# A change to a kernel

A Trainium2 kernel in raw Bass. Each change is traced through the code before it is run; then its result is given, and at the end why.

## The inputs

From the reference program:

~~~python
D_MODEL = 1024
BATCH = 1
SEQ = 256
DEPTH = 1
A_HEADS = 8
A_HEAD_DIM = 64
A_WIDTH = A_HEADS * A_HEAD_DIM
MOBA_BLOCK = 256
MOBA_TOPK = 3
MOBA_Q_CHUNK = 32
B_HEADS = 8
B_NOPE = 64
B_ROPE = 32
B_V = 64
B_WIDTH = B_HEADS * B_V
Q_LORA = 256
KV_LORA = 128
MLA_Q_BLOCK = 128
PEER_HEADS = 8
PEER_NKEYS = 128
PEER_EXPERTS = PEER_NKEYS * PEER_NKEYS
PEER_HALF = 128
PEER_QDIM = 2 * PEER_HALF
PEER_TOPK = 16
PEER_TOKEN_CHUNK = 128
ROPE_THETA = 10000.0
RMS_EPS = 1e-6
IN_WIDTHS = (A_WIDTH, A_WIDTH, A_WIDTH, Q_LORA, KV_LORA, B_ROPE, D_MODEL, D_MODEL)
IN_TOTAL = 3 * A_WIDTH + Q_LORA + KV_LORA + B_ROPE + 2 * D_MODEL
DEPTH_2 = 2
PLE_DIM = 256
N_EVEN = (DEPTH_2 + 1) // 2
N_ODD = DEPTH_2 // 2
A_WIDTH_2 = D_MODEL // 2
A_GROUPS = 4
A_GROUP_DIM = A_WIDTH_2 // A_GROUPS
A_CHUNK = 128
B_HEADS_2 = 4
B_HEAD_DIM = (D_MODEL // 2) // B_HEADS_2
B_WIDTH_2 = B_HEADS_2 * B_HEAD_DIM
B_CONV = 4
B_CHUNK = 64
C_HEADS = 8
C_HEAD_DIM = D_MODEL // (2 * C_HEADS)
Q_BLOCK = 128
def setup_inputs(seed=0):
    out = dict(first_inputs(seed))
    for name, value in second_inputs(seed + 1).items():
        if name != "x":
            out[name + "_2"] = value
    return out
def setup_inputs(seed=0):
    import zlib
    import numpy as np
    out = dict(_drawn_inputs(seed))
    spreads = {}
    factors = {'mix_norm_g': 7.725,
     'q_norm_g': 8.0,
     'kv_norm_g': 8.0,
     'ffn_norm_g': 26.08,
     'gmlp_v_gain_2': 3.643,
     'gdn_a_log_2': 3.092,
     'attn_q_gain_2': 2.991,
     'attn_k_gain_2': 3.301,
     'diff_lambda_2': 5.582,
     'ln_ple_2': 5.002}
    for name, (base, spread) in spreads.items():
        noise = np.random.default_rng([zlib.crc32(name.encode()), seed]).standard_normal(out[name].shape)
        drawn = base * np.exp(spread * noise) if base else spread * noise
        out[name] = __import__('jax').numpy.asarray(drawn.astype(out[name].dtype))
    for name, factor in factors.items():
        out[name] = (out[name] * factor).astype(out[name].dtype)
    return out
~~~

## The kernel

This version passes the check below. Parts that the changes do not touch are left out, as marked.

~~~python
from contextlib import ExitStack
import math
import numpy as np
import concourse.bass as bass
from concourse import mybir
F32 = mybir.dt.float32
F32R = mybir.dt.float32r
BF16 = mybir.dt.bfloat16
U32 = mybir.dt.uint32
I32 = mybir.dt.int32
ACT = mybir.ActivationFunctionType
ALU = mybir.AluOpType
AX_X = mybir.AxisListType.X
P = 128
SEQ, D = 256, 1024
NT = SEQ // P
KD = D // P
# ... lines 18 to 25 left out
PE_H, NKEYS, TOPK = 8, 128, 16
# ... lines 27 to 38 left out
T_START, T_QUERY, T_EXPERTS, T_EVEN, T_MLP, T_PLE, T_ODD = 0, 1, 2, 3, (4, 7), (5, 8), 6
R_START, R_QUERY, R_LAST, R_EVEN, R_MLP, R_PLE, R_ODD = 0, 1, 2, 3, (4, 7), (5, 8), 6
# ... lines 41 to 102 left out
PLAN, FIRST = chunk_plan()
# ... lines 104 to 106 left out
HALF = NKEYS // 2
QUAD = 4
STEPS = SEQ // QUAD
LOOPED = HALF - 4
# ... lines 111 to 167 left out
def program(nc, ins, out):
    ctx = ExitStack()
    with ctx:
# ... lines 171 to 174 left out
        def sem(name):
            name = SHARED.get(name, (name, 0))[0]
            if name not in sems:
                sems[name] = ctx.enter_context(nc.semaphore(name))
            return sems[name]
        def upto(name, value):
            return value + SHARED.get(name, (name, 0))[1]
        KB = 1024
        BIG, HT, MISC = 48 * KB, 176 * KB, 192 * KB
# ... lines 184 to 186 left out
        hT_hi = at("hT_hi", HT, [P, KD, SEQ], F32R)
        hT_lo = at("hT_lo", HT + 8 * KB, [P, KD, SEQ], F32R)
# ... lines 189 to 194 left out
        ident = small("ident", [P, P])
# ... lines 196 to 203 left out
        hot2 = small("hot2", [P, 2, 4, NKEYS])
# ... lines 205 to 207 left out
        hot1 = small("hot1", [P, 2, 4, NKEYS])
# ... lines 209 to 219 left out
        rstd = small("rstd", [P, 2])
# ... lines 221 to 236 left out
        assert base + misc_at[0] <= nc.sbuf_usable_end, misc_at[0]
        r12 = sum1[:, 0, :]
        rsq = sum1[:, 1, :]
        def big(name, kb, shape, dtype=F32):
# ... lines 241 to 247 stand in the diff
        GA = big("GA", 16, [P, NT, D])
        GB = big("GB", 24, [P, NT, D])
        QR = big("QR", 32, [P, NT, 16, 64])
        QTA = big("QTA", 40, [P, 8, SEQ])
# ... lines 252 to 268 left out
        M = big("M", 0, [P, NT, D])
        cT_hi = big("cT_hi", 98, [P, 3, SEQ], F32R)
        cT_lo = big("cT_lo", 101, [P, 3, SEQ], F32R)
        act_e = big("act_e", 0, [P, NKEYS, SEQ])
        QPT = big("QPT", 64, [P, 16, SEQ])
        KST = big("KST", 80, [P, 16, NKEYS])
        SC = big("SC", 88, [P, NT, 16, NKEYS])
        tk_s2 = big("tk_s2", 104, [P, 256])
        tk_v = big("tk_v", 105, [P, NT, 16, TOPK])
        tk_i = big("tk_i", 107, [P, NT, 16, TOPK], U32)
# ... lines 279 to 288 left out
        XB = at("XB", HT + 4 * KB, [P, NT, D])
        rows = big("rows", 0, [P, R_ALL])
        hq_hi = big("hq_hi", 0, [P, KD, SEQ], F32R)
        hq_lo = big("hq_lo", 8, [P, KD, SEQ], F32R)
# ... lines 293 to 295 left out
        UV = big("UV", 21, [P, NT, D])
# ... lines 297 to 331 left out
        OC = big("OC", 37, [P, NT, D])
        decATm = big("decATm", 113, [P, NT, G_H, P])
        decN = big("decN", 9, [P, NT, G_H, P])
        Q1 = big("Q1", 9, [P, NT, D])
        K1 = big("K1", 17, [P, NT, D])
        V1 = big("V1", 25, [P, NT, D])
# ... lines 338 to 342 left out
        O1 = big("O1", 73, [P, NT, D])
        SQ = big("SQ", 81, [P, NT, D])
# ... lines 345 to 350 left out
        G2 = big("G2", 81, [P, NT, D])
        x_dram = ins["x"].rearrange("(t p) d -> p t d", p=P)
        out_dram = out.rearrange("(t p) d -> p t d", p=P)
        x_spill = nc.dram_tensor("x_spill", [P, NT * D], F32).ap()
        acc = [ctx.enter_context(nc.psum_tensor(f"acc{i}", [P, 512], F32)) for i in range(4)]
        col = [ctx.enter_context(nc.psum_tensor(f"col{i}", [P, 512], F32)) for i in range(2)]
        mb = [ctx.enter_context(nc.psum_tensor(f"mb{i}", [P, 512], F32)) for i in range(2)]
        norm_banks = [col[0], col[1], mb[0], mb[1]]
        H_q = [mb[i][:, 0:SEQ] for i in range(2)]
        solve_banks = [col[1]] + acc + [col[0]]
# ... lines 361 to 371 stand in the diff
        def have_rstd(eng, which, t=NT - 1):
            eng.wait_ge(sem("rstd"), NT * which + t + 1)
        iota_ps = acc[0][:, 0:P]
        first_ps = acc[0][:, P:P + SEQ]
        index_ps = acc[1]
# ... lines 377 to 385 left out
        def src_of(j):
            name, kind, b, c0, width = PLAN[j]
            if kind == "col":
                return ins[name][b]
            if kind == "pair":
                return ins[name][2 * b * P:(2 * b + 2) * P, c0:c0 + 512].rearrange(
                    "(k p) c -> p k c", p=P)
            return ins[name][b * P:(b + 1) * P, c0:c0 + width]
# ... lines 394 to 416 left out
        def _(sp):
            sp.dma_start(X[:, 0, :], x_dram[:, 0, :]).then_inc(sem("x0_in"), 16)
            sp.dma_start(cols[:, :], ins["cols"]).then_inc(sem("cols_in"), 16)
            def load(j, src=None, i=0):
                s = j % RING
                use = j // RING + i
                if j >= RING:
                    sp.wait_ge(sem(f"hi{s}"), upto(f"hi{s}", use))
                    sp.wait_ge(sem(f"lo{s}"), upto(f"lo{s}", use))
# ... lines 426 to 429 left out
                sp.dma_start(dst, src_of(j) if src is None else src).then_inc(sem(f"raw{s}"), 16)
            j = 0
            while j < len(PLAN):
                if j == RING:
# ... lines 434 to 443 stand in the diff
                    sp.dma_start(XB[:, :, :], x_spill).then_inc(sem("x_back"), 16)
                    sp.wait_ge(sem("gate"), STEPS)
                    sp.dma_start(WST[:, :, :], ins["gmlp_w"]).then_inc(sem("wst_in"), 16)
                    sp.wait_ge(sem("W_lo"), ROWS_OVER)
                    sp.dma_start(rows[:, :], ins["rows"].to_broadcast([P, R_ALL])).then_inc(
                        sem("rows_in"), 16)
                if j in LOOPS:
                    with sp.Fori(0, LOOPS[j]) as i:
                        for q in range(4):
                            name, kind, b = PLAN[j + q][:3]
                            n = i * (PLAN[j + 4 + q][2] - b) + b
                            src = ins[name][n] if kind == "col" else ins[name][bass.ds(n * P, P), :]
# ... lines 456 to 460 left out
            for b in range(4):
                t, c = b // 2, slice((b % 2) * 512, (b % 2 + 1) * 512)
                sp.wait_ge(sem("x_ple1"), upto("x_ple1", b + 1))
                sp.dma_start(out_dram[:, t, c], X[:, t, c]).then_inc(sem("stored"), 16)
            sp.wait_ge(sem("stored"), 64)
            sp.wait_ge(sem("x_spilled"), 16)
        @block.tensor
        def _(pe):
            mm = nc.tensor.matmul
# ... lines 470 to 472 left out
            def row_chunk(j, i, hi, lo, first, last, freed=None, second_half=None, order=range(NT),
# ... lines 474 to 479 left out
                for i, (t, n) in enumerate(turns):
# ... lines 481 to 488 left out
                    mm(o, hi(t), w_hi[:, s, a:b], start=first, stop=False)
                    mm(o, hi(t), w_lo[:, s, a:b], start=False, stop=False)
                    m = mm(o, lo(t), w_hi[:, s, a:b], start=False, stop=last)
# ... lines 492 to 494 left out
            def row_group(g, freed, hi=None, lo=None, blocks=None, norm=None, before=None,
                          stream=None, last_by_half=False, **chunk):
                j0 = FIRST[g]
                hi = hi or (lambda k: lambda t: hT_hi[:, k, t * P:(t + 1) * P])
                lo = lo or (lambda k: lambda t: hT_lo[:, k, t * P:(t + 1) * P])
                count = last_of[g] - j0 + 1
                for k in range(count):
                    b = k if blocks is None else blocks[k]
                    if norm is not None:
                        block_in(norm, k)
# ... lines 505 to 510 left out
            def col_chunk(j, i, bank, norm=None, hi=hT_hi, lo=hT_lo):
                s = j % RING
                chunk_in(j, i)
                wh = w_hi[:, s, :].rearrange("p (k n) -> p k n", k=KD)
                wl = w_lo[:, s, :].rearrange("p (k n) -> p k n", k=KD)
                o = col[bank][:, 0:SEQ]
                for k in range(KD):
                    if norm is not None:
                        block_in(norm, k)
# ... lines 520 to 523 left out
            def turn_part(turn, src, t, b):
                for kk in range(2):
                    k = 2 * b + kk
                    m = pe.transpose(banks_of(turn)[b][:, kk * SEQ + t * P:kk * SEQ + (t + 1) * P],
                                     src[:, t, k * P:(k + 1) * P], ident[:, :])
                if t == NT - 1:
                    m.then_inc(sem("xnT"), 1)
# ... lines 531 to 536 left out
            def block_in(norm, k):
                pe.wait_ge(sem("hT"), KD * norm + k + 1)
# ... lines 539 to 546 left out
            pe.wait_ge(sem("ident"), 2)
# ... lines 548 to 575 left out
            def scores(u):
# ... lines 577 to 582 left out
                mm(col[u % 2][:, P:3 * P], q[:, P:2 * P], k, start=True, stop=True).then_inc(
# ... lines 584 to 591 left out
            def values(u, pt, v, o, done):
                mm(o(0), pt[:, 0:P], v(0), start=True, stop=True)
                mm(o(1), pt[:, P:2 * P], v(0), start=True, stop=False)
                mm(o(1), pt[:, 2 * P:3 * P], v(1), start=False, stop=True).then_inc(sem(done), 1)
# ... lines 596 to 606 left out
            def b_map(u):
# ... lines 608 to 612 left out
                for kk in range(2):
                    for t in range(NT):
                        m = pe.transpose(
                            mb[(u + 1) % 2][0:B_DK, kk * SEQ + t * P:kk * SEQ + (t + 1) * P],
                            (QB if b < 4 else KF)[:, t, 2 * (b % 4) + kk, :], ident[:, :])
                m.then_inc(sem("qb_T"), 1)
            def y_map(br, b, bank, done):
                for kk in range(2):
                    for t in range(NT):
                        h = 2 * (2 * b + kk)
                        m = pe.transpose(bank[:, kk * SEQ + t * P:kk * SEQ + (t + 1) * P],
                                         Y[:, br, t, h:h + 2, :].rearrange("p h d -> p (h d)"),
                                         ident[:, :])
                m.then_inc(sem(done), 1)
            def gate_b(u):
# ... lines 628 to 634 left out
                for t in range(NT):
# ... lines 636 to 638 left out
                    mm(acc[2 + t][:, :], hT_hi[:, k, rows_], w_hi[:, s, w], start=u % 8 == 0, stop=False)
                    mm(acc[2 + t][:, :], hT_hi[:, k, rows_], w_lo[:, s, w], start=False, stop=False)
                    m = mm(acc[2 + t][:, :], hT_lo[:, k, rows_], w_hi[:, s, w], start=False,
# ... lines 642 to 683 left out
            pe.wait_ge(sem("ev_br_b"), upto("ev_br_b", 2))
            fills("m", merged[0:2])
            def second_merged():
                pe.wait_ge(sem("ev_br_b"), upto("ev_br_b", 4))
# ... lines 688 to 716 stand in the diff
                    pe.wait_ge(sem("gelu"), n - 1)
                col_chunk(U0 + q, r, q % 2)
            def gates(s):
                pe.wait_ge(sem("hot"), s + 1)
                if s >= 2:
                    pe.wait_ge(sem("gated"), s - 1)
                for t in range(QUAD):
                    m = mm(mb[s % 2][:, t * P:(t + 1) * P], hot2[:, s % 2, t, :],
                           hot1[:, s % 2, t, :], start=True, stop=True)
                m.then_inc(sem("gate"), 1)
            def v_round(r, first=False, last=False):
                for q in range(4):
# ... lines 729 to 732 left out
                    row_chunk(V0 + q, r, lambda t: hi[:, q, t * P:(t + 1) * P],
                              lambda t: lo[:, q, t * P:(t + 1) * P],
                              first and q == 0, last and q == 3,
                              second_half=(lambda: pe.wait_ge(sem("u_gated"), STEPS))
                              if first and q == 0 else None)
# ... lines 738 to 743 stand in the diff
            for n in range(LOOPED, HALF):
                if n == HALF - 2:
                    pe.wait_ge(sem("sc"), 8)
                    pe.wait_ge(sem("picks"), upto("picks", 1))
# ... lines 748 to 751 left out
                u_chunk(n % 4, n // 4)
            pe.wait_ge(sem("pk_E"), upto("pk_E", 2))
            for s in range(STEPS):
                gates(s)
                u_chunk(s % 4, (HALF + s) // 4)
            v_round(0, first=True)
            with pe.Fori(1, NKEYS // 4 - 1) as r:
                v_round(r)
            v_round(NKEYS // 4 - 1, last=True)
# ... lines 761 to 764 left out
            for t in range(NT):
                m = mm(mb[0][:, t * P:(t + 1) * P], ones[:, :], RD[:, t, :], start=True, stop=True)
# ... lines 767 to 771 left out
            def token_major():
# ... lines 773 to 777 left out
                for t in range(NT):
                    mm(col[t][:, 0:G_H], masks[:, 2, :], stat[:, 16 + 4 * t:20 + 4 * t], start=True,
                       stop=True).then_inc(sem("gcT"), 1)
                fills("tok", maps[4:6], n0=4)
            def decay_rows():
                pe.wait_ge(sem("ones"), 1)
                for t in range(NT):
                    pe.wait_ge(sem("diag"), t + 1)
                    mm(col[t][:, :], ones[:, :], DG[:, t, :, :].rearrange("p h f -> p (h f)"),
                       start=True, stop=True).then_inc(sem("gcrow"), 1)
            def feature_maps(t):
                if t == 0:
                    pe.wait_ge(sem("tok_E"), upto("tok_E", 6))
                for m, (src, ready) in enumerate(((Kt, "k_map"), (KBt, "kb_map"), (Qt, "q_map"),
# ... lines 792 to 798 left out
                    for h in range(G_H):
                        x = pe.transpose(mb[f % 2][:, h * P:(h + 1) * P], src[:, t, h, :], ident[:, :])
# ... lines 801 to 811 left out
            def out_chunk(k):
                row_chunk(FIRST["out_e"] + k, 0, lambda t: hT_hi[:, k, t * P:(t + 1) * P],
                          lambda t: hT_lo[:, k, t * P:(t + 1) * P], k == 0, k == KD - 1)
# ... lines 815 to 911 left out
            def gated_projection(layer):
                turn = T_PLE[layer]
# ... lines 914 to 962 left out
            def scores1(w):
# ... lines 964 to 968 left out
                mm(col[w % 2][:, P:3 * P], q[:, P:2 * P], k, start=True, stop=True).then_inc(
# ... lines 970 to 1052 left out
            for t in range(NT):
                for n in range(2):
                    out_part(n, KD - 1, t)
            raw_T(T_MLP[1], "ev_out_o")
# ... lines 1057 to 1059 left out
        def _(act):
            f = nc.scalar.activation
            counts = {}
            def then(ins, name):
                counts[name] = counts.get(name, 0) + 1
                ins.then_inc(sem(name), 1)
                act.wait_ge(sem(name), upto(name, counts[name]))
            def split(j, i=0):
# ... lines 1068 to 1071 left out
                w = PLAN[j][4] if j < len(PLAN) else D
                f(w_hi[:, s, 0:w], w_raw[:, s, 0:w], ACT.Copy).then_inc(sem(f"hi{s}"), 1)
# ... lines 1074 to 1078 left out
            def row_squares(name, rows_):
                for t in rows_:
                    for h in range(2):
                        act.wait_ge(sem(name), upto(name, 2 * t + h + 1))
                        c = slice(h * 512, (h + 1) * 512)
                        f(junk[:, t, c], X[:, t, c], ACT.Square, scale=D ** -0.5,
                          accum_out=ss[:, t, h:h + 1]).then_inc(sem("ss"), 1)
# ... lines 1086 to 1092 stand in the diff
                        first()
            def evacuate(g, dst, func, ev, which):
                have_rstd(act, which)
                for t in range(NT):
                    for n in range(2):
                        acc_full(act, g, 2 * t + n)
                        o = dst(t, n)
                        f(o, acc[2 * t + n][:, 0:o.shape[1]], func,
                          scale=rstd[:, t:t + 1]).then_inc(sem(ev), 1)
            halves = lambda m: lambda t, n: m[:, t, n * 512:(n + 1) * 512]
            def stream_hi(name, fills=range(4)):
                for b in fills:
                    act.wait_ge(sem(name + "_T"), upto(name + "_T", b + 1))
                    f(hT_hi[:, 2 * b:2 * b + 2, :].rearrange("p k s -> p (k s)"), mb[b % 2][:, :],
                      ACT.Copy).then_inc(sem(name + "_H"), 1)
            act.wait_ge(sem("eps"), 1)
            nc.scalar.dma_start(X[:, 1, :], x_dram[:, 1, :]).then_inc(sem("x1_in"), 16)
            act.wait_ge(sem("cols_in"), 16)
            turned(T_START, first=lambda: split_to(1))
            split_to(3)
            for t in range(NT):
                act.wait_ge(sem("x1_in" if t else "x0_in"), 16)
                for h in range(2):
                    c = slice(h * 512, (h + 1) * 512)
                    f(junk[:, t, c], X[:, t, c], ACT.Square, scale=D ** -0.5,
# ... lines 1118 to 1128 left out
            f(stat[:, 4:6], stat[:, 0:2], ACT.Sqrt, bias=epsc[:, 0:1], scale=1.0 / Q_LORA).then_inc(
                sem("crms"), 1)
            f(stat[:, 6:8], stat[:, 2:4], ACT.Sqrt, bias=epsc[:, 0:1], scale=1.0 / KV_LORA).then_inc(
                sem("crms"), 1)
            split_to(FIRST["ga"] + 5)
            for b in range(4):
                act.wait_ge(sem("qa_T"), upto("qa_T", b + 1))
                f(QTA[:, 2 * b:2 * b + 2, :].rearrange("p a s -> p (a s)"), mb[b % 2][:, :],
                  ACT.Copy, scale=-A_DH ** -0.5 if b < 2 else 1.0).then_inc(sem("qa_E"), 1)
# ... lines 1138 to 1140 left out
            def copy_probs(u, dst, full, free, n, signal):
# ... lines 1142 to 1144 left out
                f(dst[:, n % 2, :], mb[n % 2][:, 0:3 * P], ACT.Copy).then_inc(sem(signal), 1)
            def gate_b(half):
                for t in range(NT):
# ... lines 1148 to 1151 left out
                    f(GB[:, t, half * 512:(half + 1) * 512], acc[2 + t][:, :], ACT.Copy,
                      scale=rstd[:, t:t + 1]).then_inc(sem("ev_gb"), 1)
            for u in range(A_H + B_H):
# ... lines 1155 to 1157 left out
                f(Pr[:, u % 2, 0:P], Sm[:, u % 2, 0:P], ACT.Exp, bias=mx[:, u, 0:1], scale=-1.0,
                  accum_out=sums[:, u, 0:1]).then_inc(sem("exp0"), 1)
                f(Pr[:, u % 2, P:3 * P], Sm[:, u % 2, P:3 * P], ACT.Exp, bias=mx[:, u, 1:2],
                  scale=-1.0, accum_out=sums[:, u, 1:2]).then_inc(sem("exp"), 1)
                if u == 1:
                    for n in range(2):
                        acc_full(act, "kvup", 2 + n)
                        kv = acc[2 + n][:, :].rearrange("p (h d) -> p h d", h=4)
                        f(KF[:, 1, 4 * n:4 * n + 4, 0:B_NOPE], kv[:, :, 0:B_NOPE], ACT.Copy)
                        f(VB[:, 1, 4 * n:4 * n + 4, :], kv[:, :, B_NOPE:], ACT.Copy).then_inc(
# ... lines 1168 to 1176 left out
                if 12 <= u <= 13:
                    b = u - 12
                    act.wait_ge(sem("yA_T"), b + 1)
                    f(yA_hi[:, 2 * b:2 * b + 2, :].rearrange("p k s -> p (k s)"), mb[(u + 1) % 2][:, :],
                      ACT.Copy).then_inc(sem("yA_H"), 1)
# ... lines 1182 to 1186 left out
            for t in range(NT):
                f(GB[:, t, :], GB[:, t, :], ACT.Sigmoid).then_inc(sem("gb_gate"), 1)
            split_to(FIRST["wout"] + 4)
            stream_hi("m")
            split_to(FIRST["query"] + 3)
# ... lines 1192 to 1209 stand in the diff
                f(act_e[:, r * 4 + q, :], col[q % 2][:, 0:SEQ], ACT.Gelu).then_inc(sem("gelu"), 1)
            def u_chunk_gated(s):
                n, known = HALF + s, QUAD * (s + 1)
                split(U0 + n + AHEAD)
                used(act, U0 + n)
                if s >= 2:
                    act.wait_ge(sem("u_gated"), s - 1)
                x = f(gelu_ps[s % 2][:, 0:known], col[n % 2][:, 0:known], ACT.Gelu)
                if known < SEQ:
# ... lines 1219 to 1225 stand in the diff
            f(tk_bv[:, :, :, :], tk_bv[:, :, :, :], ACT.Exp).then_inc(sem("best_exp"), 1)
            for n in range(LOOPED - 4, HALF):
                u_chunk(n % 4, n // 4)
            act.wait_ge(sem("x_spilled"), 16)
            act.wait_ge(sem("pk_E"), upto("pk_E", 2))
            for s in range(STEPS - 1):
                u_chunk_gated(s)
            def first_hi(q):
                f(W0_hi[:, q, :], act_e[:, q, :], ACT.Copy).then_inc(sem("W_hi"), 1)
# ... lines 1235 to 1238 left out
            def gated_hi(r, q):
# ... lines 1240 to 1243 left out
                f(W_hi[:, q, :], act_e[:, c, :], ACT.Copy).then_inc(sem("W_hi"), 1)
# ... lines 1245 to 1251 left out
            with act.Fori(1, NKEYS // 4 - 1) as r:
                v_round(r)
            v_round(NKEYS // 4 - 1, count=2)
            done[0] = FIRST["zba"] + AHEAD
            row_squares("ev_v", (0,))
            turned(T_EVEN)
# ... lines 1258 to 1262 left out
            for t in range(NT):
                x = f(RD[:, t, :], ident[:, :], ACT.Copy, scale=r12[:, t:t + 1])
# ... lines 1265 to 1268 left out
            for t in range(NT):
                acc_full(act, "zba", 2 * t + 1)
                f(stat[:, 8 * t:8 * t + 8], acc[2 * t + 1][:, 0:8], ACT.Copy,
                  scale=r12[:, t:t + 1]).then_inc(sem("ba"), 1)
            act.wait_ge(sem("sp"), upto("sp", 1))
# ... lines 1274 to 1278 left out
            for t in range(NT):
                acc_full(act, "zba", 2 * t)
                f(Z[:, t, :], acc[2 * t][:, :], ACT.Silu, scale=r12[:, t:t + 1]).then_inc(
# ... lines 1282 to 1286 left out
            act.wait_ge(sem("sp"), upto("sp", 2))
# ... lines 1288 to 1300 left out
            for t in range(NT):
                act.wait_ge(sem("gdiff"), 2 * t + 1)
                f(decA[:, t, :, :], decA[:, t, :, :], ACT.Exp, scale=-1.0).then_inc(sem("dec"), 1)
# ... lines 1304 to 1309 left out
            def times_egc(dst, src, ready, name):
                act.wait_ge(sem(ready), upto(ready, 1))
                for t in range(NT):
                    for h in range(G_H):
                        x = f(dst[:, t, h, :], src[:, t, h, :], ACT.Copy,
                              scale=egc[:, 4 * t + h:4 * t + h + 1])
                x.then_inc(sem(name), 1)
            def odd_maps(ns):
                for n in ns:
                    act.wait_ge(sem("fT_T"), upto("fT_T", n + 1))
                    f(fT[:, n % 4, n // 4, :, :].rearrange("p h d -> p (h d)"), mb[1][:, :],
                      ACT.Copy).then_inc(sem("fT_A"), 1)
# ... lines 1322 to 1327 left out
            for t in range(NT):
                acc_full(act, "uv", 2 * t)
                f(UV[:, t, 0:512], acc[2 * t][:, :], ACT.Gelu_apprx_tanh,
                  scale=r12[:, t:t + 1]).then_inc(sem("ev_uv"), 1)
                acc_full(act, "uv", 2 * t + 1)
                for g in range(M_G):
                    x = f(UV[:, t, 512 + g * P:512 + (g + 1) * P],
                          acc[2 * t + 1][:, g * P:(g + 1) * P], ACT.Gelu_apprx_tanh,
                          scale=r12[:, t:t + 1], accum_out=gsum[:, 4 * t + g:4 * t + g + 1])
# ... lines 1337 to 1348 left out
            for s, (result, _, _, _) in enumerate(SOLVE):
# ... lines 1350 to 1355 left out
                for t in range(NT):
                    if result in PLAIN:
                        n = NT * s + t
                        act.wait_ge(sem("sv"), n + 1)
                        f(plain[result][:, t, :, :].rearrange("p h f -> p (h f)"),
                          solve_banks[n % 6][:, :], ACT.Copy).then_inc(sem("sv_A"), 1)
# ... lines 1362 to 1371 left out
            def per_layer_in(layer):
                nc.scalar.dma_start(p_raw[:, :, :], ins["p"][layer]).then_inc(sem("p_in"), 16)
# ... lines 1374 to 1415 left out
            def head_squares(g):
                for t in range(NT):
                    for n in range(2):
                        act.wait_ge(sem("raw_" + g), upto("raw_" + g, 2 * t + n + 1))
                        f(SQ[:, t, n * 512:(n + 1) * 512], acc[2 * t + n][:, :], ACT.Square,
                          scale=rstd[:, t:t + 1]).then_inc(sem("ev_" + g), 1)
            for m, nxt in enumerate(("k1", "v1")):
# ... lines 1423 to 1432 left out
                f(sq32[:, :], sq32[:, :], ACT.Sqrt, bias=epsc[:, 0:1], scale=1.0 / C_DH).then_inc(
                    sem("qk_root"), 1)
            for b in range(4):
                act.wait_ge(sem("qm_T"), upto("qm_T", b + 1))
                f(QKT[:, 2 * b:2 * b + 2, :].rearrange("p a s -> p (a s)"), mb[b % 2][:, :],
                  ACT.Copy).then_inc(sem("qm_E"), 1)
# ... lines 1439 to 1448 left out
            def o1_hi(b, bank):
                act.wait_ge(sem("o1_T"), b + 1)
                f(hT_hi[:, 2 * b:2 * b + 2, :].rearrange("p k s -> p (k s)"), bank[:, :],
                  ACT.Copy).then_inc(sem("o1_H"), 1)
            for h in range(C_H):
                for w in (2 * h, 2 * h + 1):
# ... lines 1455 to 1459 left out
                    f(PR1[:, w % 4, P:3 * P], S1[:, w % 2, P:3 * P], ACT.Exp, bias=mx1[:, w, 1:2],
                      scale=-1.0, accum_out=sum1[:, w, 1:2]).then_inc(sem("exp1"), 1)
# ... lines 1462 to 1481 left out
        def _(pool):
            g = nc.gpsimd
            counts = {}
            def then(ins, name):
                counts[name] = counts.get(name, 0) + 1
                ins.then_inc(sem(name), 1)
                pool.wait_ge(sem(name), upto(name, counts[name]))
# ... lines 1489 to 1501 left out
            def rest(j, i=0):
# ... lines 1503 to 1507 left out
                g.tensor_tensor(w_lo[:, s, 0:w], w_raw[:, s, 0:w], w_hi[:, s, 0:w].bitcast(F32),
                                ALU.subtract).then_inc(sem(f"lo{s}"), 1)
# ... lines 1510 to 1545 left out
            def row_rstd():
                for t in range(NT):
# ... lines 1548 to 1551 left out
                    g.tensor_tensor(rstd[:, r], ms[:, r], minus_half[:, r], ALU.pow).then_inc(
                        sem("rstd"), 1)
# ... lines 1554 to 1558 left out
            def rotate_key():
# ... lines 1560 to 1569 left out
                g.tensor_tensor(rk[4], rk[0], rk[1], ALU.subtract).then_inc(sem("rope_k"), 1)
                g.tensor_tensor(rk[5], rk[2], rk[3], ALU.add).then_inc(sem("rope_k"), 1)
                pool.wait_ge(sem("rope_k"), 6)
                for n in range(2):
                    g.tensor_copy(KF[:, :, :, 64 + 16 * n:80 + 16 * n],
                                  rk[4 + n].unsqueeze(2).to_broadcast([P, NT, 8, 16])).then_inc(
                        sem("rope_b"), 1)
            def rotate_queries():
# ... lines 1578 to 1587 left out
                g.tensor_tensor(x1, rq[0], rq[1], ALU.subtract).then_inc(sem("rope_p"), 1)
# ... lines 1589 to 1638 left out
            while j < len(PLAN):
                if j in norm_at:
                    row_rstd()
                if j == FIRST["zba"] + 3:
                    have_rstd(pool, R_LAST)
                    g.tensor_scalar(r12, rstd[:, :], 1.0, None, ALU.mult).then_inc(sem("r1_kept"), 1)
                if j == FIRST["zba"] + 5:
# ... lines 1646 to 1648 left out
                    g.tensor_tensor(r12, r12, rstd[:, :], ALU.mult).then_inc(sem("r12"), 1)
                for layer in range(2):
                    if j == FIRST[f"gate{layer}"]:
                        row_rstd()
                        have_rstd(pool, R_MLP[layer])
                        g.tensor_tensor(rsq, rstd[:, :], rstd[:, :], ALU.mult).then_inc(
# ... lines 1655 to 1694 left out
        def _(dve):
            v = nc.vector
            counts = {}
            def then(ins, name="dve"):
                counts[name] = counts.get(name, 0) + 1
                ins.then_inc(sem(name), 1)
                dve.wait_ge(sem(name), upto(name, counts[name]))
            def go(ins, name="dve"):
                counts[name] = counts.get(name, 0) + 1
                ins.then_inc(sem(name), 1)
# ... lines 1705 to 1713 left out
            def turned(turn, hi=hT_hi, lo=hT_lo, first=None):
                for k in range(KD):
                    if k % 2 == 0:
                        dve.wait_ge(sem("hT_hi"), KD * turn + k + 2)
                    v.scalar_tensor_tensor(
                        out=lo[:, k, :],
                        in0=banks_of(turn)[k // 2][:, (k % 2) * SEQ:(k % 2 + 1) * SEQ],
                        scalar=gain_of(turn, k), in1=hi[:, k, :].bitcast(F32),
                        op0=ALU.mult, op1=ALU.subtract).then_inc(sem("hT"), 1)
                    if first and k == 1:
                        first()
            def stream_T(name, fills=range(4)):
                for b in fills:
                    dve.wait_ge(sem(name + "_H"), upto(name + "_H", b + 1))
                    k = slice(2 * b, 2 * b + 2)
                    v.tensor_tensor(hT_lo[:, k, :].rearrange("p k s -> p (k s)"), mb[b % 2][:, :],
                                    hT_hi[:, k, :].bitcast(F32).rearrange("p k s -> p (k s)"),
                                    ALU.subtract).then_inc(sem(name + "_E"), 1)
# ... lines 1732 to 1762 left out
            def first_lo():
                dve.wait_ge(sem("hi0"), 1)
                v.tensor_tensor(w_lo[:, 0, :], w_raw[:, 0, :], w_hi[:, 0, :].bitcast(F32),
                                ALU.subtract).then_inc(sem("lo0"), 1)
# ... lines 1767 to 1830 left out
            for u in range(A_H + B_H):
# ... lines 1832 to 1853 left out
                if 14 <= u <= 15:
                    b = u - 14
                    dve.wait_ge(sem("yA_H"), upto("yA_H", b + 1))
                    v.tensor_tensor(
                        yA_lo[:, 2 * b:2 * b + 2, :].rearrange("p k s -> p (k s)"), mb[(u + 1) % 2][:, :],
                        yA_hi[:, 2 * b:2 * b + 2, :].bitcast(F32).rearrange("p k s -> p (k s)"),
                        ALU.subtract).then_inc(sem("yA_E"), 1)
# ... lines 1861 to 1889 left out
            merge_gate(3)
            stream_T("m", (0,))
            merge_add(2)
            stream_T("m", (1,))
            merge_add(3)
# ... lines 1895 to 1907 stand in the diff
                then(v.match_replace(rest, values[:, 0:8], scores, LOWEST))
                then(v.max(values[:, 8:16], rest))
                then(v.max_index(index[:, 8:16], values[:, 8:16], rest))
            dve.wait_ge(sem("ev_wout"), upto("ev_wout", 4))
# ... lines 1912 to 1922 stand in the diff
            for t in range(NT):
                then(v.tensor_copy(first[:, t], tk_v[:, t, :, :].rearrange(
                    "p (h m) a -> p m h a", m=2)[:, 0]))
            for t in range(NT):
                for h in range(PE_H):
                    then(v.tensor_tensor(tk_c[:, :].rearrange("p (a b) -> p a b", a=TOPK),
                                         over(first[:, t, h, :], [P, TOPK, TOPK], 2),
                                         over(tk_v[:, t, 2 * h + 1, :], [P, TOPK, TOPK], 1),
                                         ALU.add))
                    top16(tk_bv[:, t, h, :], tk_bp[:, t, h, :], tk_c[:, :], tk_s2[:, :])
# ... lines 1933 to 1950 left out
            then(v.tensor_tensor(bv, bv, over(stat[:, 0:16], [P, 16, TOPK], 2), ALU.subtract),
# ... lines 1952 to 1961 left out
            def hot(s):
# ... lines 1963 to 1965 left out
                keys = over(iota_ps, [P, QUAD, NKEYS], 1)
                is1 = is_ps[:, :].rearrange("p (t c) -> p t c", t=QUAD)
                v.tensor_tensor(is1, keys, over(i1T[:, tok], [P, QUAD, NKEYS], 2),
                                ALU.is_equal).then_inc(sem("hot1"), 1)
                v.tensor_tensor(hot2[:, s % 2, :, :], keys, over(i2T[:, tok], [P, QUAD, NKEYS], 2),
                                ALU.is_equal).then_inc(sem("hot2"), 1)
                dve.wait_ge(sem("hot1"), s + 1)
                v.tensor_tensor(hot1[:, s % 2, :, :], is1, over(gT[:, tok], [P, QUAD, NKEYS], 2),
                                ALU.mult).then_inc(sem("hot"), 1)
                dve.wait_ge(sem("hot"), s + 1)
            def apply_gates(s):
# ... lines 1977 to 1980 left out
                v.tensor_copy(act_e[:, known:NKEYS, tok], gate[:, known:NKEYS, :]).then_inc(
# ... lines 1982 to 1991 left out
            def gated_lo(c, q, hi=W_hi, lo=W_lo):
                dve.wait_ge(sem("W_hi"), c + 1)
                v.tensor_tensor(lo[:, q, :], act_e[:, c, :], hi[:, q, :].bitcast(F32),
                                ALU.subtract).then_inc(sem("W_lo"), 1)
# ... lines 1996 to 2007 left out
            def weight_lo(j, i):
# ... lines 2009 to 2011 left out
                v.tensor_tensor(w_lo[:, s, :], w_raw[:, s, :], w_hi[:, s, :].bitcast(F32),
                                ALU.subtract).then_inc(sem(f"lo{s}"), 1)
# ... lines 2014 to 2043 left out
            then(v.tensor_tensor(sp_e, sp_e, sp_x, ALU.min), "sp")
            def softplus():
                dve.wait_ge(sem("sp_exp"), upto("sp_exp", 1))
                then(v.tensor_scalar(sp_u, sp_e, 1.0, None, ALU.add), "sp")
# ... lines 2048 to 2215 left out
            def mlp(layer):
                j0 = FIRST[f"mlp{layer}"]
                f0 = layer * D_FF // P
                def squares(blk, s):
# ... lines 2220 to 2222 left out
                    v.tensor_tensor(H_lo[:, s, :], H_q[s], H_hi[:, s, :].bitcast(F32),
                                    ALU.subtract).then_inc(sem("H"), 1)
# ... lines 2225 to 2234 left out
            def gated_projection(layer):
                turned(T_PLE[layer])
                for b in range(5):
# ... lines 2238 to 2241 left out
                    if b:
                        dve.wait_ge(sem("dve"), counts["dve"] - (b < 4))
                        t, c = (b - 1) // 2, slice(((b - 1) % 2) * 512, ((b - 1) % 2 + 1) * 512)
                        v.tensor_tensor(X[:, t, c], acc[b - 1][:, :], X[:, t, c], ALU.add).then_inc(
# ... lines 2246 to 2264 left out
            dve.wait_ge(sem("hT"), KD * (T_ODD + 1))
# ... lines 2266 to 2288 left out
            def values_out(n):
                for t in range(NT):
# ... lines 2291 to 2294 left out
                    v.tensor_scalar(V1[:, t, n * 512:(n + 1) * 512], acc[2 * n + t][:, :],
                                    rstd[:, t:t + 1], None, ALU.mult).then_inc(sem("ev_v1"), 1)
# ... lines 2297 to 2323 left out
            def o1_lo(b, bank):
                dve.wait_ge(sem("o1_H"), upto("o1_H", b + 1))
                k = slice(2 * b, 2 * b + 2)
                v.tensor_tensor(hT_lo[:, k, :].rearrange("p k s -> p (k s)"), bank[:, :],
                                hT_hi[:, k, :].bitcast(F32).rearrange("p k s -> p (k s)"),
                                ALU.subtract).then_inc(sem("o1_E"), 1)
# ... lines 2330 to 2372 left out
def kernel(**inputs):
# ... lines 2374 to 2426 left out
    ins = {k: nc.dram_tensor(f"in_{k}", x.shape, mybir.dt.from_np(x.dtype),
# ... lines 2428 to 2432 left out
~~~

## The check

Each version is built for the chip and then run in the instruction-level simulator with its race detector on. The run must end, and the outputs must be finite and agree with the reference within bounds. A version can fail by a data race, a semaphore race, a deadlock, NaN or inf, wrong values, a read of memory that it has not written, or a refusal by the build. The simulator fills memory that was never written with NaN and refuses most reads of bytes that still belong to an earlier tile.

## Change 1, to the kernel above

~~~diff
--- before.py
+++ after.py
@@ -241,7 +241,7 @@
             assert kb * KB + 4 * int(np.prod(shape[1:])) <= 128 * KB, name
             return at(name, BIG + int(kb * KB), shape, dtype)
         X = big("X", 120, [P, NT, D])
-        XN = big("XN", 98, [P, NT, D])
+        RBQ = big("RBQ", 117, [P, SEQ])
         junk = big("junk", 106, [P, NT, D])
         QK = big("QK", 0, [P, NT, 16, 64])
         VC = big("VC", 8, [P, NT, VC_W])
@@ -361,11 +361,11 @@
         map_scale = [col[0][:, 8 * i:8 * i + 8] for i in range(3)]
         map_mask = [col[0][:, P * (i + 1):P * (i + 2)] for i in range(3)]
         def banks_of(turn):
-            if turn == T_EXPERTS:
-                return acc
-            if turn in (T_QUERY,) + T_MLP:
+            if turn in (T_QUERY, T_EXPERTS) + T_MLP:
                 return [acc[0], acc[1], mb[0], mb[1]]
             return norm_banks
+        def block_of(turn, k):
+            return banks_of(turn)[k // 2][:, (k % 2) * SEQ:(k % 2 + 1) * SEQ]
         def gain_of(turn, k):
             n = 8 * GAINS.index(TURNS[turn]) + k
             return cols[:, n:n + 1]
@@ -434,10 +434,12 @@
                     sp.dma_start(pos_i[:, :], ins["positions"]).then_inc(sem("pos_in"), 16)
                     sp.dma_start(rows_f[:, :], ins["freqs"].to_broadcast([P, N_FREQ])).then_inc(
                         sem("freq_in"), 16)
+                if j == FIRST["query"] + 5:
+                    sp.wait_ge(sem("ev_wout"), upto("ev_wout", 4))
+                    sp.dma_start(KST[:, :, :], ins["sub_keys"]).then_inc(sem("keys_in"), 16)
                 if j == FIRST["query"] + 8:
                     sp.wait_ge(sem("ev_wout"), upto("ev_wout", 4))
                     sp.dma_start(x_spill, X[:, :, :]).then_inc(sem("x_spilled"), 16)
-                    sp.dma_start(KST[:, :, :], ins["sub_keys"]).then_inc(sem("keys_in"), 16)
                 if j == FIRST["zba"]:
                     used(sp, V0 + 1)
                     sp.wait_ge(sem("x_spilled"), 16)
@@ -688,29 +690,34 @@
                 fills("m", merged[2:4], n0=2)
             row_group("wout", "ev_br_b", stream="m", before=(2, second_merged),
                       freed_at=lambda t, n: 2 * n + t + 1)
+            def key_scores(b):
+                if b == 0:
+                    pe.wait_ge(sem("keys_in"), 16)
+                    block_in(T_EXPERTS, KD - 1)
+                pe.wait_ge(sem("qp"), 4 * b + 4)
+                for t in range(NT):
+                    if 2 * b + t >= 2:
+                        pe.wait_ge(sem("sc"), 2 * b + t - 1)
+                    for q in range(4):
+                        n = 4 * b + q
+                        m = mm(mb[t][:, q * P:(q + 1) * P], QPT[:, n, t * P:(t + 1) * P],
+                               KST[:, n, :], start=True, stop=True)
+                    m.then_inc(sem("scT"), 1)
             raw_T(T_QUERY, "ev_wout")
             for n in range(16):
-                if n == 4:
+                if n == 2:
                     for t in range(NT):
-                        pe.wait_ge(sem("xn1" if t else "xn0"), 1)
-                        for b in range(4):
-                            turn_part(T_EXPERTS, XN, t, b)
+                        have_rstd(pe, R_QUERY, t)
+                        m = mm(acc[2][:, t * P:(t + 1) * P],
+                               rstd[:, t:t + 1].to_broadcast([P, P]), ident[:, :],
+                               start=True, stop=True)
+                    m.then_inc(sem("rq_row"), 1)
                 if n >= 2:
                     pe.wait_ge(sem("qp"), n - 1)
                 col_chunk(FIRST["query"] + n, 0, n % 2, norm=T_QUERY if n == 0 else None,
                           hi=hq_hi, lo=hq_lo)
-            pe.wait_ge(sem("keys_in"), 16)
-            pe.wait_ge(sem("qp"), 16)
-            for t in range(NT):
-                for b in range(4):
-                    f = 4 * t + b
-                    if f >= 2:
-                        pe.wait_ge(sem("sc"), f - 1)
-                    for q in range(4):
-                        n = 4 * b + q
-                        m = mm(mb[f % 2][:, q * P:(q + 1) * P], QPT[:, n, t * P:(t + 1) * P],
-                               KST[:, n, :], start=True, stop=True)
-                    m.then_inc(sem("scT"), 1)
+                if n in (6, 9, 12):
+                    key_scores((n - 6) // 3)
             def u_chunk(q, r):
                 n = r * 4 + q
                 if not (isinstance(n, int) and n < 2):
@@ -738,6 +745,8 @@
             block_in(T_EXPERTS, KD - 1)
             for q in range(4):
                 u_chunk(q, 0)
+                if q == 0:
+                    key_scores(3)
             with pe.Fori(1, LOOPED // 4) as r:
                 for q in range(4):
                     u_chunk(q, r)
@@ -1086,7 +1095,7 @@
             def turned(turn, dst=hT_hi, first=None):
                 for k in range(KD):
                     if k % 2 == 0:
-                        act.wait_ge(sem("xnT"), 4 * turn + k // 2 + 1)
+                        act.wait_ge(sem("xnT"), 4 * (turn - (turn > T_EXPERTS)) + k // 2 + 1)
                     f(dst[:, k, :], banks_of(turn)[k // 2][:, (k % 2) * SEQ:(k % 2 + 1) * SEQ],
                       ACT.Copy, scale=gain_of(turn, k)).then_inc(sem("hT_hi"), 1)
                     if first and k == 1:
@@ -1192,18 +1201,23 @@
             row_squares("ev_wout", (0,))
             turned(T_QUERY, hq_hi)
             row_squares("ev_wout", (1,))
-            have_rstd(act, R_QUERY)
-            f(XN[:, 1, :], X[:, 1, :], ACT.Copy, scale=rstd[:, 1:2]).then_inc(sem("xn1"), 1)
+            def key_scores(b):
+                for t in range(NT):
+                    act.wait_ge(sem("scT"), 2 * b + t + 1)
+                    f(SC[:, t, 4 * b:4 * b + 4, :].rearrange("p a n -> p (a n)"), mb[t][:, :],
+                      ACT.Copy, scale=rstd[:, t:t + 1]).then_inc(sem("sc"), 1)
             for n in range(16):
-                if n == 4:
-                    turned(T_EXPERTS)
+                if n == 3:
+                    for k in range(KD):
+                        if k % 2 == 0:
+                            act.wait_ge(sem("fullT"), k + 2)
+                        f(hT_hi[:, k, :], block_of(T_EXPERTS, k), ACT.Copy).then_inc(
+                            sem("hT_hi"), 1)
                 split_to(FIRST["query"] + n + 4)
+                if n in (7, 10, 13):
+                    key_scores((n - 7) // 3)
                 used(act, FIRST["query"] + n)
                 f(QPT[:, n, :], col[n % 2][:, 0:SEQ], ACT.Copy).then_inc(sem("qp"), 1)
-            for b in range(8):
-                act.wait_ge(sem("scT"), b + 1)
-                f(SC[:, b // 4, 4 * (b % 4):4 * (b % 4) + 4, :].rearrange("p a n -> p (a n)"),
-                  mb[b % 2][:, :], ACT.Copy, scale=rstd[:, b // 4:b // 4 + 1]).then_inc(sem("sc"), 1)
             def u_chunk(q, r):
                 split(U0 + q + AHEAD, r)
                 used(act, U0 + q, r)
@@ -1219,7 +1233,11 @@
                     x = f(act_e[:, n, known:SEQ], col[n % 2][:, known:SEQ], ACT.Gelu)
                 x.then_inc(sem("gelu"), 1)
             assert done[0] == U0 + AHEAD
-            with act.Fori(0, LOOPED // 4 - 1) as r:
+            for q in range(4):
+                if q == 1:
+                    key_scores(3)
+                u_chunk(q, 0)
+            with act.Fori(1, LOOPED // 4 - 1) as r:
                 for q in range(4):
                     u_chunk(q, r)
             act.wait_ge(sem("best"), upto("best", 1))
@@ -1895,13 +1913,20 @@
             stream_T("m", (2, 3))
             residual("wout")
             turned(T_QUERY, hq_hi, hq_lo)
-            have_rstd(dve, R_QUERY, 0)
-            v.tensor_scalar(XN[:, 0, :], X[:, 0, :], rstd[:, 0:1], None, ALU.mult).then_inc(
-                sem("xn0"), 1)
             gf = cols[:, 8 * GAINS.index("final"):8 * GAINS.index("final") + KD]
             ge = cols[:, 8 * GAINS.index("ln_e"):8 * GAINS.index("ln_e") + KD]
             then(v.tensor_tensor(ge, ge, gf, ALU.mult))
-            turned(T_EXPERTS)
+            dve.wait_ge(sem("rq_row"), 1)
+            then(v.tensor_copy(RBQ[:, :], acc[2][:, 0:SEQ]))
+            for k in range(KD):
+                v.scalar_tensor_tensor(out=block_of(T_EXPERTS, k), in0=block_of(T_EXPERTS, k),
+                                       scalar=gain_of(T_EXPERTS, k), in1=RBQ[:, :], op0=ALU.mult,
+                                       op1=ALU.mult).then_inc(sem("fullT"), 1)
+            for k in range(KD):
+                if k % 2 == 0:
+                    dve.wait_ge(sem("hT_hi"), KD * T_EXPERTS + k + 2)
+                v.tensor_tensor(hT_lo[:, k, :], block_of(T_EXPERTS, k),
+                                hT_hi[:, k, :].bitcast(F32), ALU.subtract).then_inc(sem("hT"), 1)
             def top16(values, index, scores, rest):
                 then(v.max(values[:, 0:8], scores))
                 then(v.max_index(index[:, 0:8], values[:, 0:8], scores))
@@ -1912,11 +1937,11 @@
             dve.wait_ge(sem("iota"), 1)
             dve.wait_ge(sem("hT"), KD * (T_EXPERTS + 1))
             then(v.tensor_copy(iota_ps, iota_row[:, :]))
-            for t in range(NT):
-                for n in range(16):
-                    if n % 4 == 0:
-                        dve.wait_ge(sem("sc"), 4 * t + n // 4 + 1)
-                    top16(tk_v[:, t, n, :], tk_i[:, t, n, :], SC[:, t, n, :], tk_s2[:, 0:NKEYS])
+            for b in range(4):
+                for t in range(NT):
+                    dve.wait_ge(sem("sc"), 2 * b + t + 1)
+                    for n in range(4 * b, 4 * b + 4):
+                        top16(tk_v[:, t, n, :], tk_i[:, t, n, :], SC[:, t, n, :], tk_s2[:, 0:NKEYS])
             index = index_ps[:, :].rearrange("p (t n a) -> p t n a", t=NT, n=16)
             first = first_ps.rearrange("p (t h a) -> p t h a", t=NT, h=PE_H)
             then(v.tensor_copy(index, tk_i[:, :, :, :]))
~~~

### Trace

1. The diff in order.
- XN (BIG 98..106 KB) goes. RBQ, [P, 256] F32, takes BIG 117..118 KB.
- `banks_of(T_EXPERTS)` becomes acc[0], acc[1], mb[0], mb[1]. `block_of` is new.
- SP: the KST load (`keys_in`) moves from query+8 to query+5.
- PE: the XN transposes go. Two matmuls go into acc[2], and the second increments `rq_row`. `key_scores(b)` runs after query chunks 6, 9, 12 and after `u_chunk(0, 0)`. The waits `keys_in` 16 and `qp` 16 after the query loop go.
- ACT: the `xnT` value is shifted. `have_rstd(act, R_QUERY)` and `xn1` go. The hT_hi copies move to n == 3 behind `fullT`. SC is evacuated at n = 7, 10, 13 and after `u_chunk(0, 0)`.
- DVE: `xn0` goes. acc[2] is copied to RBQ, four banks are scaled in place (`fullT`), and hT_lo is formed. top16 runs b-outer, t-inner.

2. Row of rstd. `mm(acc[2][:, t*P:(t+1)*P], rstd[:, t:t+1].to_broadcast([P, P]), ident)` gives out[m, n] = sum over k of rstd[k]*ident[k, n] = rstd[n] on every partition, which is the token-wise factor for a [feature, token] block. The second `start=True` in acc[2] clears bits of the bank but, as the Trainium skill's PSUM page states, not data, so columns 0..127 survive. The operands are SBUF F32 and the output is PSUM F32. acc[2] held wout results; DVE takes it up only after `residual("wout")`, and `have_rstd(pe, R_QUERY, t)` cannot pass before the row squares, which wait on `ev_wout` 4. acc[2] is free.

3. In-place scaling. Are ACT's readings of the raw banks finished? DVE's `turned(T_QUERY, ...)` waits `hT_hi` up to 8 + 6 + 2 = 16, which is all ACT copies of that turn. Its own reads come before `then(...)` waits on later DVE instructions. The operation has in0 in PSUM, in1 = RBQ in SBUF and an F32 output in PSUM, so only one tensor input is in PSUM. RBQ is written by `then(v.tensor_copy(...))`, whose wait closes the same-engine read-after-write.

4. Bank sharing between DVE and ACT. ACT waits `fullT` 2 at k = 0, 4 at k = 2, 8 at k = 6: both halves of a bank are scaled before ACT opens it. DVE's lo pass waits `hT_hi` 16 + 0 + 2 = 18 first and 24 last, so both ACT reads of the bank are over. No bank is touched by both at once.

5. Turn counts. `xnT` now gets 4 for T_START, 4 for T_QUERY and none for T_EXPERTS. T_EVEN = 3 waits from 4*2 + 1 = 9, and turn 8 from 4*7 + 1 = 29. These fit. `hT_hi` and `hT` still gain 8 each in T_EXPERTS.

6. Does ACT read rstd unordered now that its own wait is gone? The read is in `key_scores`, after `scT` 1. PE waited rstd at n == 2, well before issuing those matmuls. The chain Pool, PE, `scT`, ACT orders it.

7. Deadlock around n = 2..7. PE issues `rq_row` before chunk 2, after `rstd`. DVE then gives `fullT` 8. ACT at n = 3 has already given `qp` 3, and PE may run chunks 2, 3 and 4. After ACT's copies DVE gives `hT` 24. PE after chunk 6 waits `keys_in` 16, `hT` 24 and `qp` 4. None of these needs ACT's n = 7, where ACT waits `scT` 1 and 2. At n = 9 PE needs `qp` 8 and `sc` 1, 2, given at ACT's n = 7. At n = 12 it needs `qp` 12 and `sc` 3, 4, given at ACT's n = 10. No cycle.

8. Banks of `key_scores`. `mb[t]` with f = 2b + t is used by f and f + 2. The wait `sc` >= f - 1 covers evacuation f - 2. The first use is behind `block_in(T_EXPERTS, KD - 1)`, which is after DVE's last read of mb[1].

9. KST and SC bytes. KST is 80..88 and SC 88..104; hq ends at 16 and QPT is 64..80. The load still waits `ev_wout` 4. `act_e` row n sits at n KB, so `u_chunk(0, 0)` writes 0..1 KB in hq_hi. That ACT write follows a wait for the PE chunk, later in PE order than all hq reads. Other names near 117 KB are in left-out lines, so they carry no verdict.

10. top16 order. DVE waits `sc` 2b + t + 1 and reads SC[:, t, 4b..4b+3], the rows ACT wrote for that count. The indices agree. The last two counts come from ACT after `u_chunk(0, 0)`, and PE issues b = 3 after its own `u_chunk(0, 0)`. ACT and PE have the same order.

11. Waits lost with the removed PE block. The old `pe.wait_ge(sem("qp"), 16)` stood between query chunk 15 and `u_chunk(0, 0)`. What stands there now? Query chunk n uses `col[n % 2]`: chunk 14 fills col[0], chunk 15 fills col[1]. Before chunk 15 PE waits `qp` >= 14, meaning chunks 0..13 are evacuated. The tuple (6, 9, 12) adds no wait at 13, 14 or 15. Next comes `block_in(T_EXPERTS, KD - 1)`, satisfied since chunk 6. Then `u_chunk(0, 0)` has n = 0, so `if not (isinstance(n, int) and n < 2)` skips the `gelu` wait, and `col_chunk(U0 + q, r, q % 2)` writes col[0].

12. The reader is ACT's `f(QPT[:, 14, :], col[0][:, 0:SEQ], ACT.Copy)`, which makes `qp` 15. Nothing waits for 15 before PE's write; the next `qp` wait is the 16 in `key_scores(3)`, after `u_chunk(0, 0)`.

13. Could the weight wait in `chunk_in(U0)` order it? That function's body is left out, but its source can be placed. ACT calls `split_to(FIRST["query"] + n + 4)` and asserts `done[0] == U0 + AHEAD` after n = 15, so done is query + 19. With U0 = query + 16, the split of U0 is made at n = 13, by `split_to(query + 17)`, before even the evacuation of 13. The lo half needs only that hi half and the raw data. Neither carries evacuation 14. A wait on `sc` does not help: `sc` 6 comes at ACT's n = 13, also before evacuation 14.

14. `u_chunk(1, 0)` on col[1] is behind `key_scores(3)`'s `qp` 16, so chunk 15's evacuation is ordered. The hole is exactly one bank, col[0], chunk 14 against U chunk 0. PE may normally be late because chunk 15 takes time, so values might survive, but no semaphore orders the PE write after the ACT read.

15. Weighing: the arithmetic, counts, bank handover and progress all close. The unordered pair of step 12 is present on every schedule as a missing edge, and a race detector is expected to report it as a write over a PSUM read in col[0]. The forecast is a data race.

Verdict before the run: it fails with a data race (chance of passing: 7 in 100).

### Result

The version failed with a data race.

~~~text
PsumBankConflict: PSUM bank conflict (core 0): PE WRITE(col0) and the earlier Activation READ(col0) both use PSUM bank 4, partitions 0-31, and nothing orders them: the earlier instruction is Activation instruction #204 and engine PE is only synchronized with Activation instructions through #202.
Prior Instruction I-8234 : ACT Activation wait:S[used1]>=17 out=[dt.float32@QPT_122_set+3584:[[4096, 128], [1, 256]]] in=[dt.float32@col0_set:[[512, 128], [1, 256]], 0, 1, 0] func=ActivationFunctionType.Copy  update:S[qp]++1
Current Instruction I-2492 :  PE Matmult wait:S[lo3]>=17 out=[dt.float32@col0_set:[[512, 128], [1, 256]]] in=[dt.float32r@hT_hi_52_set:[[2048, 128], [1, 256]], dt.float32r@w_hi_50_set+3072:[[4096, 128], [1, 128]]] start_tensor_calc=True stop_tensor_calc=False tile_size=(128, 128) tile_position=(0, 0) 
~~~

## Trying a fix

Step 11 and step 12 found this fault. `QPT+3584` is row 14, so Activation #204 is evacuation 14 reading `col0`, PSUM bank 4. PE, synchronized only through #202, writes `col0` in `u_chunk(0, 0)`. The repair must supply `qp` 15 before that write.

~~~diff
--- before.py
+++ after.py
@@ -744,4 +744,5 @@
                               if first and q == 0 else None)
             block_in(T_EXPERTS, KD - 1)
+            pe.wait_ge(sem("qp"), 15)
             for q in range(4):
                 u_chunk(q, 0)
~~~

ACT gives `qp` 15 after query chunk 14, which PE has already issued, so the wait ends and orders the read of `col0` before the write. Chunk 15 on `col1` stays covered by the `qp` 16 in `key_scores(3)`. No count or byte moves. The risk left is a second fault hidden so far: RBQ at 117 KB against left-out names, or the peeled ACT loop. The printed orders close, so passing is likelier. Chance of passing: 80 in 100.

The patched version passed the check.

The run confirms that ordering chunk 14's evacuation before `u_chunk(0, 0)` suffices for the simulator's check; the patched version was not run on a chip. The patch cures the fault with the exact count, 15. It rules out the overlap of U chunk 0's matmuls with that evacuation, which was the fault itself, and takes back no part of the change. The printed code shows no other place to mend, since `key_scores(3)` already guards chunk 15's bank.

## Why change 1 failed

The deciding rule is in the message: both accesses use one PSUM bank and "nothing orders them". Before the change, `pe.wait_ge(sem("qp"), 16)` after the query loop protected both `col` banks.

A chip has the same missing edge. The Trainium skill's PSUM page says that a TensorE write and a ScalarE read of one bank and quadrant at once raise `PSUM_COLLISION` and can return wrong data. Chunk 15's matmuls lie between, so an overlap needs ScalarE to be late. The failing version was not run on a chip.

The trace in hindsight. The forecast was right, and steps 11 to 13 decided it.

Step 2 is false for t = 0: "cannot pass before the row squares, which wait on `ev_wout` 4". Row 0's squares wait only to 2. What orders acc[2] is PE's own `ev_wout` waits, up to 4, in `raw_T(T_QUERY, "ev_wout")`, behind DVE's `residual("wout")`.

Step 7's "needs `qp` 12 and `sc` 3, 4, given at ACT's n = 10" is wrong for `qp` 12, which comes at n = 11. No cycle results.

Step 2's use of `residual` and step 5's count of `xnT` per turn rest partly on left-out lines. The patched version's pass leaves no checker fault in the row product, the in-place scaling or the new interleaving.

To carry over. When a block between two loops that alternate over the same PSUM banks is moved, list its semaphore waits and check that the next loop's first write to each bank is still ordered after that bank's last evacuation, by a wait of its own or through a chain of others, especially where the loop skips its own wait on its first trips.
